# A change to a kernel

A Trainium2 kernel in raw Bass. Each change is traced through the code before it is run; then its result is given, and at the end why.

## The inputs

From the reference program:

~~~python
D_MODEL = 2048
BATCH = 1
SEQ = 256
DEPTH = 2
MEM_LEN = 256
HEAD_DIM = 128
MIX_W = D_MODEL
MEM_HEADS = 4
MEM_W = MEM_HEADS * HEAD_DIM
POOL_W = MIX_W - MEM_W
POOL_WINDOWS = (2, 4, 8, 16)
POOL_GROUPS = len(POOL_WINDOWS)
POOL_GC = POOL_W // POOL_GROUPS
NSA_W = MIX_W - MEM_W
NSA_HEADS = NSA_W // HEAD_DIM
NSA_KV_HEADS = 4
NSA_GROUP = NSA_HEADS // NSA_KV_HEADS
NSA_KV_W = NSA_KV_HEADS * HEAD_DIM
CMP_LEN = 32
CMP_STRIDE = 16
CMP_HID = 256
SEL_LEN = 64
SEL_TOPK = 16
WINDOW = 512
Q_CHUNK = 32
ROT_DIM = HEAD_DIM // 4
ROPE_THETA = 500000.0
NORM_EPS = 1e-6
FORCE_SCORE = 1e4
NEG_INF = -1e30
DEPTH_2 = 1
CHUNK = 64
Q_BLOCK = 128
HEAD_DIM_2 = 64
N_HEADS_DIFF = D_MODEL // (4 * HEAD_DIM_2)
N_HEADS_SB = D_MODEL // (4 * HEAD_DIM_2)
N_HEADS_CH = D_MODEL // (4 * HEAD_DIM_2)
DIFF_WIDTH = N_HEADS_DIFF * 2 * HEAD_DIM_2
SB_WIDTH = N_HEADS_SB * HEAD_DIM_2
CH_WIDTH = N_HEADS_CH * HEAD_DIM_2
MIX_WIDTH = DIFF_WIDTH + SB_WIDTH + CH_WIDTH
LEFT_CHUNKS = 8
def setup_inputs(seed=0):
    out = dict(first_inputs(seed))
    for name, value in second_inputs(seed + 1).items():
        if name != "x":
            out[name + "_2"] = value
    return out
def setup_inputs(seed=0):
    import zlib
    import numpy as np
    out = dict(_drawn_inputs(seed))
    spreads = {}
    factors = {'mem_norm_g': 8.0,
     'kv_norm_g': 5.76,
     'lambda_q2_2': 8.0,
     'lambda_k2_2': 7.136,
     'diff_subln_2': 2.77,
     'sb_norm_2': 2.828,
     'ch_norm_2': 2.772,
     'conv_b_2': 7.008,
     'cmp_pe': 5.885,
     'lambda_q1_2': 64.0,
     'lambda_k1_2': 8.0,
     'ffn_norm_2': 3.381}
    for name, (base, spread) in spreads.items():
        noise = np.random.default_rng([zlib.crc32(name.encode()), seed]).standard_normal(out[name].shape)
        drawn = base * np.exp(spread * noise) if base else spread * noise
        out[name] = jnp.asarray(drawn.astype(out[name].dtype))
    for name, factor in factors.items():
        out[name] = (out[name] * factor).astype(out[name].dtype)
    return out
~~~

## The kernel

This version passes the check below. Parts that the changes do not touch are left out, as marked.

~~~python
from contextlib import ExitStack
import math
import numpy as np
import concourse.bass as bass
from concourse import mybir
F32 = mybir.dt.float32
F32R = mybir.dt.float32r
I32 = mybir.dt.int32
BF16 = mybir.dt.bfloat16
ALU = mybir.AluOpType
ACT = mybir.ActivationFunctionType
AX = mybir.AxisListType
D = 2048
T = 256
# ... lines 15 to 17 left out
NR = 3
UWP = UW + 64
SHIFT = 8
# ... lines 21 to 48 left out
def constants():
# ... lines 50 to 74 left out
    half = 16
    inv = np.power(np.float32(500000.0), -np.arange(half, dtype=np.float32) * np.float32(2.0) / np.float32(32)).astype(np.float32)
    put("inv", np.concatenate([inv, inv])[:, None])
    put("sgn", np.where(a < 16, -1.0, 1.0)[:, None])
    return c
EPV = (1e-6, 1e-5, 1e-12)
SCALE = float(np.float32(128 ** -0.5))
# ... lines 82 to 88 stand in the diff
MPIECE = [(0, 0), (256, 128), (128, 256), (384, 384)]
NORM = {n: i for i, n in enumerate(("mem_c", "x_c", "kv", "kv_c", "eff", "eff_c", "eff_a", "ffn"))}
HEAD = {"mem0": 0, "nsa": 4, "mem1": 16}
YAT = {"mem0": 0, "pool": 4, "nsa": 16, "mem1": 28, "ch": 32, "sb": 36, "diff": 40}
ZAT = {t: i for i, t in enumerate([("zm", 0, j) for j in range(4)] + [("z", j) for j in range(12)]
                                  + [("zq", j) for j in range(12)] + [("zm", 1, j) for j in range(4)])}
def mem_piece(j):
    return [f"l_mem{n}" for n, (a, b) in enumerate(MEMP) if a <= j < b][0]
# ... lines 97 to 99 left out
    for _ in range(2):
# ... lines 101 to 114 left out
    def wait_ge(self, name, value):
        if self.met.get(name, 0) < value:
            self.e.wait_ge(self.sems[name], value)
            self.met[name] = value
# ... lines 119 to 133 left out
    for _ in range(n):
        yield
    yield from steps
class Plan:
    def __init__(self, A):
        self.A = A
        self.units, self.end, self.bank, self.out, self.half, self.zb = [], {}, {}, {}, {}, []
# ... lines 141 to 143 left out
    def unit(self, ap, n, shift=0):
        self.units.append((ap, n, shift))
    def take(self, tile):
        self.bank[tile] = ("g", self.takes % 2)
        self.takes += 1
    def close(self, tile, by="out"):
        self.end[tile] = len(self.units)
# ... lines 151 to 192 left out
    def down(self, hv):
# ... lines 194 to 215 left out
def plan(A):
    P = Plan(A)
# ... lines 218 to 242 left out
    P.between = P.compress()
# ... lines 244 to 251 left out
    for _ in P.between:
# ... lines 253 to 277 left out
    for hv in range(2):
        first = 22 * hv
        if hv == 0:
            P.group([(n, j) for j in range(2) for n in ("wg", "wu")], "gu")
            first = 2
# ... lines 283 to 287 left out
class Memory:
    def __init__(self, nc, ctx):
        def alloc(stack, name, shape, dt=F32):
            return stack.enter_context(nc.sbuf_tensor("s_" + name, shape, dt))
        def fix(name, shape, dt=F32):
            return alloc(ctx, name, shape, dt)
        self.ST = fix("stage", [128, NS, UW])
# ... lines 295 to 297 left out
        self.WH, self.WL = self.W[:, :, 0, :], self.W[:, :, 1, :]
        self.X = fix("x", [128, KT, T])
# ... lines 300 to 311 left out
        self.EPS = fix("eps", [128, 4])
# ... lines 313 to 322 left out
        self.PSS = ctx.enter_context(nc.psum_tensor("pss", [128, 2, 512], F32))
        self.PST = ctx.enter_context(nc.psum_tensor("pst", [128, 2, 512], F32))
        self.PSO = [ctx.enter_context(nc.psum_tensor(f"pso{i}", [128, 512], F32)) for i in range(2)]
# ... lines 326 to 358 left out
        self.VCMP = alloc(l1, "vcmp", [128, 4, 128])
# ... lines 360 to 370 left out
        self.PCS = alloc(l1p, "pcs", [128, 2, 3, 4, 32])
# ... lines 372 to 397 left out
        ff = ExitStack()
        self.HID = alloc(ff, "hid", [128, 2, 22, T], F32R)
        self.GG = [alloc(ff, f"gg{i}", [128, T]) for i in range(2)]
        self.CV = [alloc(ff, f"cv{i}", [128, T]) for i in range(2)]
        self.UU = [alloc(ff, f"uu{i}", [128, T]) for i in range(2)]
        self.HH = [alloc(ff, f"hh{i}", [128, T]) for i in range(2)]
# ... lines 404 to 410 stand in the diff
        ff.close()
        all_.close()
    def con(self, n, w, rows=128):
# ... lines 414 to 422 left out
    def weights(self, c, part, n, shift):
        if n == KT * 36:
            return self.gate_weights(c % NR)[:, :, 36 * part:36 * part + 36]
        return self.W[:, c % NR, part, shift:shift + n]
    def staged(self, c, n):
        s = self.ST[:, c % NS, 0:n]
        return s.rearrange("p (k c) -> p k c", k=KT) if n == KT * 36 else s
    def hid(self, part):
        return self.HT[:, part, :, :].rearrange("p a (h n) -> p a h n", h=4)[:, :, :, 0:16]
    def product(self, bank):
# ... lines 433 to 438 stand in the diff
    return slice(512 * n, 512 * n + 512)
def both(R):
    return lambda k: (R[:, 0, k, :], R[:, :, k, :], R[:, 1, k, :])
def tensor_program(e, S, P, M):
    w, side, done = Waits(e, S), Side(), [0]
    held = {}
    ident, ones = M.con("ident", 128), M.ONE[:, :]
    def vacant(*banks):
        for b in banks:
            if b in held:
                w.wait_ge(*held[b])
    def unit():
        done[0] += 1
        side.tick()
    def three(o, wh, wl, x, first, last):
        xh, xl = x
        e.matmul(o, wh, xh, start=first, stop=False)
        e.matmul(o, wh, xl, start=False, stop=False)
        return e.matmul(o, wl, xh, start=False, stop=last)
    def ready(name, base=0):
        return lambda k: w.wait_ge(name + "l", base + k + 1)
    def b_unit(o, nk, k0, first, last, x, ready, mw=128):
        c = done[0]
        r = c % NR
        if c:
            w.wait_ge("wl", c + 1)
        for kk in range(nk):
            ws = slice(kk * mw, kk * mw + mw)
            ready(k0 + kk)
            xh, xx, _ = x(k0 + kk)
            begin, end = first and kk == 0, last and kk == nk - 1
            e.matmul(o, M.WH[:, r, ws], xx, start=begin, stop=False)
            m = e.matmul(o[:, T:2 * T], M.WL[:, r, ws], xh, start=False, stop=end)
        m.then_inc(S["units"], 1)
    def tile(t, x, ready, sizes=(8, 8), k0=0, mw=128):
        bank = P.bank[t]
        vacant(bank)
        held[bank] = P.out[t]
        k = k0
        for n, nk in enumerate(sizes):
            b_unit(M.product(bank)[0:mw, :], nk, k, n == 0, n == len(sizes) - 1, x, ready, mw)
            k += nk
# ... lines 481 to 495 stand in the diff
            for k, p, n in steps:
                ws = slice(128 * n, 128 * n + 128)
                if k == 0:
                    vacant(P.bank[tiles[p]])
                    held[P.bank[tiles[p]]] = P.out[tiles[p]]
                if u in (0, 6, 7) or p == 0:
# ... lines 502 to 512 stand in the diff
                hook()
            unit()
    def pair(t, x, ready):
        banks = [P.bank[t, i] for i in range(2)]
        vacant(banks[0])
        for u in range(8):
            c = done[0]
            r = c % NR
            w.wait_ge("wl", c + 1)
            steps = [(kk, i) for i in range(2) for kk in range(2)] if u in (0, 7) else [(kk, i) for kk in range(2) for i in range(2)]
            for n, (kk, i) in enumerate(steps):
# ... lines 524 to 527 left out
                xh, _, xl = x(k)
                ts, ws = slice(128 * i, 128 * i + 128), slice(SHIFT + 512 * kk, SHIFT + 512 * kk + 512)
# ... lines 530 to 533 left out
                if u == 7 and n == 1:
                    m.then_inc(S["half"], 1)
# ... lines 536 to 539 left out
    def residual(name, x, ready, order=(0, 1), early=4, sizes=(8, 8)):
# ... lines 541 to 546 left out
    def down(hv):
        x, there = both(M.HID), ready("hid", 22 * hv)
        def products(n, u, r, steps):
            for kk, t in steps:
                k = 2 * u + kk
                there(k)
                xh, _, xl = x(k)
                ts, ws = slice(128 * t, 128 * t + 128), slice(SHIFT + 512 * kk, SHIFT + 512 * kk + 512)
                o = down_bank(M, n, t)
                e.matmul(o, xh[:, ts], M.WH[:, r, ws], start=(k == 0), stop=False)
                e.matmul(o, xh[:, ts], M.WL[:, r, ws], start=False, stop=False)
                m = e.matmul(o, xl[:, ts], M.WH[:, r, ws], start=False, stop=(k == 21))
# ... lines 559 to 564 stand in the diff
                held["st"[n % 2], t] = ("added", 2 * (4 * hv + n) + t + 1)
            apart = 8 if hv and n == 3 else 11
            for u in range(apart):
                w.wait_ge("wl", done[0] + 1)
                products(n, u, done[0] % NR, [(kk, t) for kk in range(2) for t in range(2)]).then_inc(S["units"], 1)
                unit()
            c = done[0]
# ... lines 572 to 580 stand in the diff
                for _ in range(4):
                    yield
                vacant(("t", t))
                w.wait_ge(*P.out["wo2", 4 * q + 3])
                for j in range(4):
                    m = e.transpose(M.PST[:, t, 128 * j:128 * j + 128], M.X[:, 4 * q + j, 128 * t:128 * t + 128], ident)
                m.then_inc(S["flip"], 1)
                held["t", t] = ("flat", 2 * q + t + 1)
# ... lines 589 to 610 left out
    def token_rows(n, ticks):
        for _ in range(ticks):
# ... lines 613 to 615 left out
        w.wait_ge("eps", 5)
# ... lines 617 to 621 left out
    def lam():
        for _ in range(14):
# ... lines 624 to 626 left out
        e.matmul(M.PSO[0][:, 0:2], ones[0:64, :], M.LAM[:, 4:6], start=True, stop=True).then_inc(S["lam_mm"], 1)
# ... lines 628 to 641 left out
        for _ in range(4):
# ... lines 643 to 654 left out
    def pool_group(g):
        for i in range(3):
            tile(("z", 3 * g + i), H0, ready("h0"))
        for a, nt in ((0, 2), (2, 1)):
# ... lines 659 to 662 left out
            for i in range(a, a + nt):
                bank = ("t", 0) if i == 2 else ("o", i)
                o = M.PST[:, 0, 0:T] if i == 2 else M.PSO[i][:, 0:T]
                vacant(bank)
                for k in range(3):
                    ws = slice(((i - a) * 3 + k) * 128, ((i - a) * 3 + k + 1) * 128)
# ... lines 669 to 679 left out
    def compress():
        for v in range(2):
# ... lines 682 to 684 left out
            for m in range(8):
# ... lines 686 to 690 left out
                for i in range(4):
                    ws = slice(i * 256, i * 256 + 256)
# ... lines 693 to 713 left out
            for k in range(2):
                ws = slice(k * 128, k * 128 + 128)
# ... lines 716 to 727 left out
    def gate_tile():
        bank = P.bank["gate"]
        vacant(bank)
        held[bank] = P.out["gate"]
# ... lines 732 to 748 left out
        for _ in range(8):
# ... lines 750 to 785 left out
        for _ in range(4):
# ... lines 787 to 827 left out
        for _ in range(5 if p == 3 else 4):
# ... lines 829 to 865 left out
        for _ in range(7):
# ... lines 867 to 893 left out
    def diff_head(h):
# ... lines 895 to 907 left out
        for _ in range(5):
# ... lines 909 to 920 left out
        vacant(("o", n % 2))
        ob, vs = M.PSO[n % 2], slice(h * 128, h * 128 + 128)
        e.matmul(ob[:, 0:T], M.VA[:, 0, vs], M.PT2[:, 0:256], start=True, stop=False)
        e.matmul(ob[:, 128:T], M.VA[:, 1, vs], M.PT2[:, 256:384], start=False, stop=True).then_inc(S["l2_o"], 1)
        held["o", n % 2] = ("y_w", YAT["diff"] + h + 1)
        yield
# ... lines 927 to 932 stand in the diff
    side.start(token_rows("x_c", 13))
    group([("mk", 1, j) for j in range(4)], Y, ready("m1"))
# ... lines 935 to 1013 left out
    for hv in range(2):
        first = 22 * hv
        if hv == 0:
            group([(n, j) for j in range(2) for n in ("wg", "wu")], Y, ready("hf"), ffn_hook)
            side.start(flips())
            first = 2
# ... lines 1020 to 1024 left out
def scalar_program(e, S, P, M):
    w, side, done = Waits(e, S), Side(), [0]
    def split():
        c = done[0]
        if c >= NTOT:
            return
        done[0] += 1
        _, n, shift = P.units[c]
        w.wait_ge(f"st{c % NS}", 16 * (c // NS + 1))
        if c >= NR:
            w.wait_ge("units", c - NR + 1)
        e.activation(M.weights(c, 0, n, shift), M.staged(c, n), ACT.Copy).then_inc(S["wh"], 1)
    def nxt(n=1):
        for _ in range(n):
# ... lines 1039 to 1042 left out
    def high(R, j, src, gain, name):
        e.activation(R[:, 0, j, :], src, ACT.Copy, scale=gain).then_inc(S[name + "h"], 1)
    def rsqrt(n, dst, src, eps):
        i = NORM[n]
        w.wait_ge("nr_mm", i + 1)
        e.activation(dst, src, ACT.Ln, scale=1.0 / D, bias=M.EPS[:, eps:eps + 1]).then_inc(S["nr_act"], 1)
        w.wait_ge("nr_act", 2 * i + 1)
        e.activation(dst, dst, ACT.Exp, scale=-0.5).then_inc(S["nr_act"], 1)
# ... lines 1051 to 1054 left out
    def v_tile(t, dst, rc):
        w.wait_ge("units", P.end[t, 1])
        e.activation(dst, M.product(P.bank[t, 1])[:, :], ACT.Copy, scale=M.RC[rc][:, 1:2]).then_inc(S["out_act"], 1)
# ... lines 1058 to 1062 left out
    def put_y(y, R, j):
        w.wait_ge("y_w", y + 1)
        e.activation(R[:, 0, j, :], M.YT[y % 2][:, :], ACT.Copy).then_inc(S["y_hi"], 1)
    def silu(*t):
        i = ZAT[t]
        yield
        w.wait_ge(*P.out[t])
        if i >= 2:
            w.wait_ge("z_d", i - 1)
# ... lines 1072 to 1081 stand in the diff
    def mem1():
        for j in range(KT):
            high(M.RY, j, M.MEM[:, j, :], M.vec("mg1", j), "m1")
            yield
    def token_norm(n, rc, ticks):
        i = NORM[n]
        for _ in range(ticks):
# ... lines 1089 to 1099 left out
        w.wait_ge("eps", 5)
        w.wait_ge("csm", i + 1)
        e.activation(M.RC[rc][:, :], M.CSM[:, i, :], ACT.Ln, scale=1.0 / D, bias=M.EPS[:, 0:1]).then_inc(S["nr_act"], 1)
        w.wait_ge("nr_act", 2 * i + 1)
        e.activation(M.RC[rc][:, :], M.RC[rc][:, :], ACT.Exp, scale=-0.5).then_inc(S["nr_act"], 1)
        for _ in range(4):
            yield
        w.wait_ge("nr_mm", i + 1)
        e.activation(M.RB[i][:, :], M.PSO[i % 2][:, 0:T], ACT.Copy).then_inc(S["nr_rb"], 1)
    def x_high():
        w.wait_ge("units", P.end[("mv", 0), 1])
# ... lines 1111 to 1114 left out
    def setup():
        for _ in range(6):
# ... lines 1117 to 1119 left out
        for _ in range(6):
# ... lines 1121 to 1127 left out
        e.activation(M.LV[:, 0:2], M.PSO[0][:, 0:2], ACT.Exp).then_inc(S["lam_act"], 1)
    def mem_head(l, j):
# ... lines 1130 to 1137 left out
        for i in range(2):
            x = e.activation(src[:, i * T:i * T + T], M.PSS[:, j % 2, i * T:i * T + T], ACT.Exp,
                             bias=sv[:, 4 + i:5 + i], accum_out=sv[:, 8 + i:9 + i])
        x.then_inc(S["at_ex"], 1)
        for _ in range(3):
# ... lines 1143 to 1146 left out
        e.activation(pt[j % 2][:, 0:512], M.PST[:, 0, :], ACT.Copy).then_inc(S["at_pt"], 1)
# ... lines 1148 to 1249 left out
        for _ in range(3):
# ... lines 1251 to 1254 left out
        for _ in range(3):
# ... lines 1256 to 1281 left out
        e.activation(r, r, ACT.Exp, scale=-0.5).then_inc(S["hn_act"], 1)
# ... lines 1283 to 1291 left out
        for _ in range(4 if p == 3 else 3):
# ... lines 1293 to 1305 left out
    def sb_pair(p):
# ... lines 1307 to 1325 left out
        e.activation(M.CU[:, 0, :, :], sc[:, :, :], ACT.Copy).then_inc(S["sb_act"], 1)
# ... lines 1327 to 1329 left out
        e.activation(s2[:, :, :], s2[:, :, :], ACT.Exp).then_inc(S["sb_exp"], 1)
# ... lines 1331 to 1338 left out
    def diff_head(h):
# ... lines 1340 to 1350 left out
        for _ in range(4):
# ... lines 1352 to 1354 left out
        e.activation(M.PT2[:, 0:384], M.PST[:, 0, 0:384], ACT.Copy).then_inc(S["l2_pt"], 1)
# ... lines 1356 to 1365 left out
    def hidden(j):
        i, hv = j % 22, j // 22
# ... lines 1368 to 1371 left out
        e.activation(M.CV[j % 2][:, :], M.GG[j % 2][:, :], ACT.Identity, scale=M.vec("cw2", j), bias=M.vec("cb", j)).then_inc(S["ff_c"], 1)
# ... lines 1373 to 1379 left out
        w.wait_ge("units", P.end["wo2", KT - 1] if hv == 0 else P.end["wd", 0, 3])
        e.activation(M.HID[:, 0, i, :], M.HH[j % 2][:, :], ACT.Copy).then_inc(S["hidh"], 1)
    def flips():
        for q in range(4):
            for t in range(2):
# ... lines 1385 to 1387 left out
                e.activation(M.OT[:, t, block(q)], M.PST[:, t, :], ACT.Copy).then_inc(S["flat"], 1)
    def square_out(n, t):
        w.wait_ge("added", 2 * (4 + n) + t + 1)
# ... lines 1391 to 1396 stand in the diff
            square_out(n, t)
    def scale_out(n, t):
        w.wait_ge("xg", 2 * n + t + 1)
        src = M.OT[:, t, block(n)]
        e.activation(src, src, ACT.Copy, scale=M.FR[:, t:t + 1]).then_inc(S["f_act"], 1)
# ... lines 1402 to 1410 left out
    for half, name in enumerate(("st_a", "st0")):
        ws = slice(512 * half, 512 * half + 512)
        e.dma_start(M.ST[:, 0, ws], P.units[0][0][:, ws]).then_inc(S[name], 16)
# ... lines 1414 to 1425 stand in the diff
    side.start(token_norm("mem_c", 0, 9))
    for j in range(6, KT, 2):
        mem0(j)
# ... lines 1429 to 1451 left out
    def post_kv(j):
        w.wait_ge(*P.out["wo0", j])
        w.wait_ge("units", P.end["z", 11])
# ... lines 1455 to 1460 left out
    w.wait_ge("units", P.end["wo0", KT - 1])
# ... lines 1462 to 1487 left out
    def post_c(j):
        w.wait_ge(*P.out["wo1", j])
        w.wait_ge("gfa", 1)
        w.wait_ge("units", P.end["zm", 1, 3])
# ... lines 1492 to 1497 left out
        e.activation(M.PSQ[j % 2][:, :], M.X[:, j, :], ACT.Square).then_inc(S["sqp"], 1)
        e.activation(M.ZT[j % 2][:, :], M.X[:, j, :], ACT.Square, scale=M.vec("fing", j)).then_inc(S["sqg"], 1)
# ... lines 1500 to 1518 left out
    def post_f(j):
        w.wait_ge(*P.out["wo2", j])
        w.wait_ge("units", P.end["ka", 7])
        high(M.RY, j, M.X[:, j, :], M.vec("ffng", j), "hf")
    residual("wo2", post_f, early=12)
    for hv in range(2):
        first = 22 * hv
        if hv == 0:
# ... lines 1527 to 1533 left out
            first = 2
        for j in range(first, 22 * hv + 22):
# ... lines 1536 to 1538 left out
        for n in range(4):
            nxt(11)
            if hv and n == 0:
                tables()
# ... lines 1543 to 1558 stand in the diff
    if k < 12:
        return ("l2_o", 5 + (k - 4) // 2) if k % 2 else ("sb_lo", (k - 4) // 2 + 1)
    return "l2_tr", k - 12 + 5
def vector_program(e, S, P, M):
    w, side, done, chained = Waits(e, S), Side(), [0], [0]
    def split():
        c = done[0]
        if c >= NTOT:
            return
        done[0] += 1
        _, n, shift = P.units[c]
        w.wait_ge("wh", c + 1)
        e.tensor_tensor(M.weights(c, 1, n, shift), M.staged(c, n), M.weights(c, 0, n, shift), ALU.subtract).then_inc(S["wl"], 1)
    def nxt(n=1):
        for _ in range(n):
# ... lines 1574 to 1580 left out
    def low(R, j, src, gain, name):
        w.wait_ge(name + "h", j + 1)
        e.scalar_tensor_tensor(R[:, 1, j, :], src, gain, R[:, 0, j, :].bitcast(F32), ALU.mult, ALU.subtract).then_inc(S[name + "l"], 1)
    def refine(n, r, src, tmp, add):
        i = NORM[n]
        w.wait_ge("nr_act", 2 * i + 2)
        e.scalar_tensor_tensor(tmp, src, add, r, ALU.add, ALU.mult).then_inc(S["nr_dve"], 1)
        w.wait_ge("nr_dve", 3 * i + 1)
        e.scalar_tensor_tensor(tmp, tmp, -0.5 / D, r, ALU.mult, ALU.mult).then_inc(S["nr_dve"], 1)
        w.wait_ge("nr_dve", 3 * i + 2)
        e.scalar_tensor_tensor(r, tmp, 1.5, r, ALU.add, ALU.mult).then_inc(S["nr_dve"], 1)
# ... lines 1592 to 1597 left out
    def whole(t):
        w.wait_ge("units", P.end[t])
# ... lines 1600 to 1602 left out
    def scaled(t, dst, scale, rb, rows=128):
# ... lines 1604 to 1607 left out
        else:
            e.scalar_tensor_tensor(dst, dst, scale, M.RB[rb][0:rows, :], ALU.mult, ALU.mult).then_inc(S["out"], 1)
    def tiles(name, n, dst, scale, rb):
# ... lines 1611 to 1614 left out
    def v_pair(t, dst, rc, n, ahead=2):
        nxt(8 - ahead)
        normed(n)
        w.wait_ge("half", P.half[t])
        e.tensor_scalar(dst, M.product(P.bank[t, 0])[:, :], M.RC[rc][:, 0:1], None, ALU.mult).then_inc(S["out"], 1)
# ... lines 1620 to 1624 left out
    def silu(*t):
# ... lines 1626 to 1633 left out
        e.scalar_tensor_tensor(dst[:, :], M.ET[i % 2][:, :], 1.0, M.ZT[i % 2][:, :], ALU.add, ALU.mult).then_inc(S["z_d"], 1)
# ... lines 1635 to 1642 left out
    def mem0(j):
        low(M.RH, j, M.MEM[:, j, :], M.vec("mg0", j), "m0")
    def mem1():
# ... lines 1646 to 1655 stand in the diff
            yield
        w.wait_ge("sqt", 2 * i + 2)
        e.tensor_reduce(M.CSM[:, i, :], M.CSQ[:, i, :, :], AX.X, ALU.add).then_inc(S["csm"], 1)
        yield
        yield
        refine(n, M.RC[rc][:, :], M.CSM[:, i, :], M.CW[:, 0:2], EPV[0] * D)
# ... lines 1662 to 1670 left out
        for _ in range(5):
# ... lines 1672 to 1739 left out
        for _ in range(3):
# ... lines 1741 to 1769 left out
    def add(t, j):
# ... lines 1771 to 1800 left out
    def rope(r, x2, cos, sin, n, wd, rr, made, by="rp"):
# ... lines 1802 to 1807 left out
        e.tensor_tensor(rr, rr, sin.unsqueeze(1).broadcast_to([32, n, wd]), ALU.mult).then_inc(S[by + "_m"], 1)
        e.tensor_tensor(x2, x2, cos.unsqueeze(1).broadcast_to([32, n, wd]), ALU.mult).then_inc(S[by + "_m"], 1)
        yield
        w.wait_ge(by + "_m", 2 * r + 2)
        e.tensor_tensor(x2, x2, rr, ALU.add).then_inc(S[by + "_c"], 1)
# ... lines 1813 to 1823 left out
    def compress():
# ... lines 1825 to 1838 left out
        for v in range(2):
# ... lines 1840 to 1846 left out
            w.wait_ge("units", P.end["cw1", v])
            w.wait_ge("z_d", 16)
            e.tensor_reduce(M.ZT[v][:, :], M.PST[:, 0, :].rearrange("p (s t) -> p t s", s=2), AX.X, ALU.add).then_inc(S["hsum"], 1)
# ... lines 1850 to 1858 left out
            e.tensor_tensor(hs, M.PSS[:, 0, 0:128], he, ALU.mult).then_inc(S["hcs"], 1)
# ... lines 1860 to 1862 left out
            e.tensor_tensor(M.hid(1), hs.rearrange("p (a h n) -> p a h n", a=2, h=4), M.hid(0).bitcast(F32), ALU.subtract).then_inc(S["htl"], 1)
            yield
            if v == 0:
                zb(1, 1)
            w.wait_ge("units", P.end["cw2", v])
# ... lines 1868 to 1874 stand in the diff
                x.then_inc(S["cmp"], 1)
            split()
            if v == 0:
# ... lines 1878 to 1887 left out
    def cmp_softmax():
# ... lines 1889 to 1904 left out
        chain(e.tensor_reduce(st, cv[:, :, :, 0:15], AX.X, ALU.add))
# ... lines 1906 to 1908 left out
        w.wait_ge("gts", 1)
        chain(e.tensor_tensor(st, st, M.GT[:, :, 0:36:3], ALU.mult))
        for t in range(2):
# ... lines 1912 to 1918 stand in the diff
        x.then_inc(S["pcs"], 1)
    def nsa_head(h):
        n = HEAD["nsa"] + h
# ... lines 1922 to 1925 left out
        maxima(n, M.PSS, "at_mx")
# ... lines 1927 to 1933 left out
        for _ in range(4):
# ... lines 1935 to 1937 left out
        e.tensor_tensor(put(YAT["nsa"] + h), M.PSO[h % 2][:, 0:T], M.ZS1[h % 4][:, :], ALU.mult).then_inc(S["y_w"], 1)
    def eff_norms():
# ... lines 1940 to 1946 left out
        for j in range(KT):
            w.wait_ge("hcl", j + 1)
            e.scalar_tensor_tensor(M.X[:, j, :], M.X[:, j, :], M.vec("fing", j), M.RB[0][:, :], ALU.mult, ALU.mult).then_inc(S["x2"], 1)
            yield
    def finish_head(n, gain, const):
# ... lines 1952 to 1956 left out
        e.scalar_tensor_tensor(put(YAT["ch"] + n), M.PSO[n % 2][:, 0:T], gain, r, ALU.mult, ALU.mult).then_inc(S["y_w"], 1)
    def ch_pair(p):
# ... lines 1959 to 1965 left out
        e.tensor_tensor(sc[:, :, 128:384], M.PSS[:, :, 128:384], bt, ALU.add).then_inc(S["ch_bias"], 1)
# ... lines 1967 to 1973 left out
        for _ in range(7 if p == 3 else 6):
            yield
        finish_head(p, M.vec("chn", p), 1.0)
    def sb_pair(p):
# ... lines 1978 to 1985 left out
        e.tensor_tensor(s2[:, :, :], z, neg, ALU.add).then_inc(S["sb_neg"], 1)
        for _ in range(4):
# ... lines 1988 to 1990 left out
        e.scalar_tensor_tensor(sc[:, :, :], s2[:, :, :], 0.0, sc[:, :, :], ALU.max, ALU.add).then_inc(S["sb_max"], 1)
# ... lines 1992 to 1995 left out
        e.tensor_tensor(s2[:, :, :], s2[:, :, :], M.PST[:, :, 0:384], ALU.subtract).then_inc(S["sb_log"], 1)
        for _ in range(5):
# ... lines 1998 to 2020 left out
        for _ in range(4 if h == 7 else 6):
            yield
        finish_head(8 + h, M.vec("subln", 0), 1.0 - LAM0)
    def hidden(j):
# ... lines 2025 to 2028 left out
        e.scalar_tensor_tensor(cv[:, 1:T], gg[:, 0:T - 1], M.vec("cw1", j), cv[:, 1:T], ALU.mult, ALU.add).then_inc(S["ff_v"], 1)
        w.wait_ge("ff_v", 2 * j + 1)
        e.scalar_tensor_tensor(cv[:, 2:T], gg[:, 0:T - 2], M.vec("cw0", j), cv[:, 2:T], ALU.mult, ALU.add).then_inc(S["ff_v"], 1)
# ... lines 2032 to 2034 left out
        w.wait_ge(*P.out["wu", j])
        if j >= 2:
# ... lines 2037 to 2048 stand in the diff
    side.start(mem_norm())
    for j in range(6, KT, 2):
# ... lines 2051 to 2161 left out
        for c, (n, scale) in enumerate((("qa", 0.125), ("ka", None))):
# ... lines 2163 to 2166 left out
    def post_f(j):
        low(M.RY, j, M.X[:, j, :], M.vec("ffng", j), "hf")
# ... lines 2169 to 2171 left out
    def add_down(hv, n, t):
        w.wait_ge(*down_done(P, hv, n, t))
        if hv:
            w.wait_ge("added", 2 * n + t + 1)
        else:
# ... lines 2177 to 2200 stand in the diff
        scaled(("wg", j), M.GG[j % 2][:, :], None, 0)
        side.start(hidden(j))
    def wu(j):
# ... lines 2204 to 2206 left out
    for hv in range(2):
        first = 22 * hv
        if hv == 0:
# ... lines 2210 to 2217 left out
            first = 2
        for j in range(first, 22 * hv + 22):
# ... lines 2220 to 2222 left out
            wu(j)
            nxt()
        for n in range(4):
# ... lines 2226 to 2235 stand in the diff
    def ticks(n):
        for _ in range(n):
            side.tick()
# ... lines 2239 to 2244 left out
    def square(acc, j, src, name):
# ... lines 2246 to 2253 left out
        e.tensor_tensor(acc, acc, b, ALU.add).then_inc(S[name], 1)
    def normalize(pieces, name):
        for ap, scale in pieces:
            x = e.tensor_scalar(ap, ap, scale, None, ALU.mult)
        x.then_inc(S[name], 1)
    def put_y(y, R, j):
        w.wait_ge("y_hi", y + 1)
        e.tensor_tensor(R[:, 1, j, :], M.YT[y % 2][:, :], R[:, 0, j, :].bitcast(F32), ALU.subtract).then_inc(S["y_lo"], 1)
# ... lines 2262 to 2269 left out
        for _ in range(4):
            yield
        put_y(YAT[f"mem{l}"] + j, (M.RY, M.RH)[l], 12 + j)
    def windows(g):
# ... lines 2274 to 2291 left out
        e.tensor_tensor(dst[:, :, :], dst[:, :, :], ub[:, :, :], ALU.subtract).then_inc(S["win"], 1)
    def rp_split(g):
        w.wait_ge("rph", g + 1)
        w.wait_ge("win", g + 1)
        e.tensor_tensor(M.RP[g % 2][:, 1, :, :], M.PP[(1, 0, 1, 0)[g]][:, :, :], M.RP[g % 2][:, 0, :, :].bitcast(F32), ALU.subtract).then_inc(S["rpl"], 1)
# ... lines 2297 to 2306 left out
        for _ in range(5):
# ... lines 2308 to 2310 left out
        for _ in range(5):
# ... lines 2312 to 2341 left out
        for _ in range(4 if p == 3 else 3):
            yield
        square_parts(p)
        for _ in range(4):
# ... lines 2346 to 2349 left out
        for _ in range(6):
# ... lines 2351 to 2353 left out
        for _ in range(3):
            yield
        square_parts(4 + p)
        for _ in range(4):
# ... lines 2358 to 2366 left out
        for _ in range(4):
            yield
        square_parts(8 + h)
        for _ in range(1 if h == 7 else 4):
            yield
        put_y(YAT["diff"] + h, M.RH, h)
    def hidden(j):
        i = j % 22
        for _ in range(5):
            yield
        w.wait_ge("hidh", j + 1)
        e.tensor_tensor(M.HID[:, 1, i, :], M.HH[j % 2][:, :], M.HID[:, 0, i, :].bitcast(F32), ALU.subtract).then_inc(S["hidl"], 1)
# ... lines 2379 to 2388 left out
    e.memset(M.ONE[:, :], 1.0).then_inc(S["eps"], 1)
    for i in range(3):
        e.memset(M.EPS[:, i:i + 1], EPV[i]).then_inc(S["eps"], 1)
    e.memset(M.OEPS[:, :], EPV[0]).then_inc(S["eps"], 1)
# ... lines 2393 to 2412 left out
    def post_kv(j):
        w.wait_ge(*P.out["wo0", j])
        square(M.ACC[0][:, :], j, M.X[:, j, :], "sqk")
    residual(post_kv)
    ticks(8)
    w.wait_ge("units", P.end["wo0", KT - 1])
# ... lines 2419 to 2425 stand in the diff
    ticks(24)
# ... lines 2427 to 2433 stand in the diff
        side.start(nsa_head(h))
    for j in range(4):
        ticks(2)
        side.start(mem_head(1, j))
    def post_c(j):
        for acc, src, made, name in ((M.ACC[0], M.PSQ, "sqp", "sqc1"), (M.ACC[1], M.ZT, "sqg", "sqc2")):
# ... lines 2440 to 2442 left out
            else:
                w.wait_ge(name, j)
                e.tensor_tensor(acc[:, :], acc[:, :], src[j % 2][:, :], ALU.add).then_inc(S[name], 1)
# ... lines 2446 to 2463 left out
    for hv in range(2):
        first = 22 * hv
        if hv == 0:
# ... lines 2467 to 2470 left out
            first = 2
        for j in range(first, 22 * hv + 22):
# ... lines 2473 to 2475 left out
        for n in range(4):
            ticks(11)
            if hv and n < 3:
                for t in range(2):
                    w.wait_ge("sqx", 2 * n + t + 1)
# ... lines 2481 to 2486 stand in the diff
    def weights():
        c = issued[0]
        if c >= NTOT:
            return
        issued[0] += 1
        ap, n, _ = P.units[c]
        if c >= NS:
            w.wait_ge("wl", c - NS + 1)
        e.dma_start(M.ST[:, c % NS, 0:n], ap).then_inc(S[f"st{c % NS}"], 16)
    def memory(n):
        a, b = MEMP[n]
        e.dma_start(M.MEM[:, a:b, :], A["mem"][:, a:b, :]).then_inc(S[f"l_mem{n}"], 16)
    def weight_units(n):
# ... lines 2500 to 2515 stand in the diff
    weight_units(2)
    e.dma_start(M.PI[:, :], A["pos"]).then_inc(S["l_pos"], 16)
    e.dma_start(M.LAM[:, 0:4], A["lam"]).then_inc(S["l_lam"], 16)
    for g in range(4):
        e.dma_start(M.X[:, 4 * g:4 * g + 4, :], A["x"][:, 4 * g:4 * g + 4, :]).then_inc(S[f"l_x{g}"], 16)
        weight_units(2)
    w.wait_ge("sqt", 2)
    e.dma_start(M.TM[:, :, :], A["xt"]).then_inc(S["l_tm1"], 16)
    while issued[0] < P.end["wo1", KT - 1] + 9:
        weights()
# ... lines 2526 to 2529 left out
    while issued[0] < P.end["wo2", KT - 1] + 12:
        weights()
    w.wait_ge("units", P.end["wo2", KT - 1])
# ... lines 2533 to 2543 stand in the diff
        assert len(P.units) == NTOT, len(P.units)
        S = Sems(nc, ctx)
        M = Memory(nc, ctx)
        block = ctx.enter_context(nc.Block())
        @block.tensor
        def _(e):
            tensor_program(e, S, P, M)
        @block.scalar
# ... lines 2552 to 2637 left out
~~~

## The check

Each version is built for the chip and then run in the instruction-level simulator with its race detector on. The run must end, and the outputs must be finite and agree with the reference within bounds. A version can fail by a data race, a semaphore race, a deadlock, NaN or inf, wrong values, a read of memory that it has not written, or a refusal by the build. The simulator fills memory that was never written with NaN and refuses most reads of bytes that still belong to an earlier tile.

## Change 1, to the kernel above

~~~diff
--- before.py
+++ after.py
@@ -82,7 +82,7 @@
 LAM0 = 0.8 - 0.6 * math.exp(-0.3 * 0)
 BIG = 12582912.0
 TAU = 2 * math.pi
-MEMP = ((0, 1), (1, 2), (2, 4), (4, 8), (8, 12), (12, 16))
+MEMP = ((0, 1), (1, 2), (2, 4), (4, 6), (6, 8), (8, 12), (12, 16))
 HALVES = [(i + 16) % 32 for i in range(32)]
 CSEG = [(0, 128), (128, 384)]
 CPIECE = [(0, 0), (128, 128), (256, 256)]
@@ -404,7 +404,8 @@
         self.OT = alloc(ff, "ot", [128, 2, D])
         self.FG = alloc(ff, "fg", [128, D])
         self.JK = [alloc(ff, f"jk{i}", [128, 512]) for i in range(2)]
-        self.SS = alloc(ff, "ss", [128, 2, 4])
+        self.SS = alloc(ff, "ss", [128, 2, 5])
+        self.FB = alloc(ff, "fb", [128, 2])
         self.FS = alloc(ff, "fs", [128, 2])
         self.FR = alloc(ff, "fr", [128, 2])
         self.FW = alloc(ff, "fw", [128, 2])
@@ -433,6 +434,8 @@
         return self.PSG[bank[1]] if bank[0] == "g" else self.PST[:, bank[1], :]
 def down_bank(M, n, t):
     return (M.PSS, M.PST)[n % 2][:, t, :]
+def last_bank(M):
+    return M.PSS[:, 0, 0:256]
 def down_done(P, hv, n, t):
     return ("units", P.end["wd", hv, n]) if t else ("down", 4 * hv + n + 1)
 def block(n):
@@ -481,15 +484,34 @@
             if n == len(sizes) - 1:
                 assert done[0] + 1 == P.end[t], t
             unit()
+    def first_unit(tiles, x, ready):
+        for t in tiles:
+            held[P.bank[t]] = P.out[t]
+        for k in range(2):
+            xh, xx, _ = x(k)
+            ready(k)
+            w.wait_ge(("wh_a", "wh")[k], 1)
+            for n in range(4):
+                ws = slice(512 * k + 128 * n, 512 * k + 128 * n + 128)
+                e.matmul(M.product(P.bank[tiles[n]])[:, :], M.WH[:, 0, ws], xx, start=k == 0, stop=False)
+            w.wait_ge(("wl_a", "wl")[k], 1)
+            for n in range(4):
+                ws = slice(512 * k + 128 * n, 512 * k + 128 * n + 128)
+                m = e.matmul(M.product(P.bank[tiles[n]])[:, T:2 * T], M.WL[:, 0, ws], xh, start=False, stop=False)
+        m.then_inc(S["units"], 1)
     def group(tiles, x, ready, hook=None):
         for u in range(8):
             c = done[0]
             r = c % NR
-            if c:
+            if c == 0:
+                first_unit(tiles, x, ready)
+                unit()
+                continue
+            if c > 1:
                 w.wait_ge("wl", c + 1)
             if u >= 6:
                 steps = [(12 + n % 4, 2 * u - 12 + n // 4, n) for n in range(8)]
-            elif u or not c:
+            elif u:
                 steps = [(2 * u + n // 4, n % 4, n) for n in range(8)]
             else:
                 steps = [(kk, p, 4 * kk + p) for p in (2, 3, 0, 1) for kk in range(2)]
@@ -502,11 +524,9 @@
                     ready(k)
                 o = M.product(P.bank[tiles[p]])
                 xh, xx, _ = x(k)
-                if c == 0:
-                    w.wait_ge("wh" if n >= 4 else "wh_a", 1)
+                if c == 1:
+                    w.wait_ge(*(("wl", 2) if n >= 4 else ("wl_a", 2)))
                 e.matmul(o[:, :], M.WH[:, r, ws], xx, start=k == 0, stop=False)
-                if c == 0:
-                    w.wait_ge("wl" if n >= 4 else "wl_a", 1)
                 m = e.matmul(o[:, T:2 * T], M.WL[:, r, ws], xh, start=False, stop=k == 15)
             m.then_inc(S["units"], 1)
             if hook is not None and u == 3:
@@ -559,6 +579,25 @@
                 if k == 21 and t == 0:
                     m.then_inc(S["down"], 1)
             return m
+        def last_columns(c):
+            for h in range(2):
+                if h:
+                    vacant(("s", 0))
+                o = last_bank(M) if h else down_bank(M, 3, 1)[:, 0:256]
+                for u in range(8, 11):
+                    r = (c + u - 8) % NR
+                    for kk in range(2):
+                        k = 2 * u + kk
+                        xh, _, xl = x(k)
+                        ws = slice(SHIFT + 512 * kk + 256 * h, SHIFT + 512 * kk + 256 * h + 256)
+                        e.matmul(o, xh[:, 128:256], M.WH[:, r, ws], start=h == 1 and k == 16, stop=False)
+                        e.matmul(o, xh[:, 128:256], M.WL[:, r, ws], start=False, stop=False)
+                        m = e.matmul(o, xl[:, 128:256], M.WH[:, r, ws], start=False, stop=k == 21)
+                    if h:
+                        m.then_inc(S["units"], 1)
+                        unit()
+                if not h:
+                    m.then_inc(S["down"], 1)
         for n in range(4):
             for t in range(2):
                 vacant(("st"[n % 2], t))
@@ -572,9 +611,8 @@
             for u in range(apart, 11):
                 w.wait_ge("wl", c + u - apart + 1)
                 products(n, u, (c + u - apart) % NR, [(0, 0), (1, 0)])
-            for u in range(apart, 11):
-                products(n, u, (c + u - apart) % NR, [(0, 1), (1, 1)]).then_inc(S["units"], 1)
-                unit()
+            if apart < 11:
+                last_columns(c)
     def flips():
         for q in range(4):
             for t in range(2):
@@ -927,6 +965,9 @@
         head_norm(n, M.ONR[:, :], 128)
     H, Y = both(M.RH), both(M.RY)
     H0 = H
+    w.wait_ge("eps", 1)
+    for n in range(11):
+        e.matmul(M.PSO[0][:, 0:128], ones, ones, start=True, stop=True)
     side.start(token_rows("mem_c", 15))
     group([("mk", 0, j) for j in range(4)], H, ready("m0"))
     pair(("mv", 0), H, ready("m0"))
@@ -1072,10 +1113,10 @@
         if i >= 16:
             w.wait_ge("htl", 2)
         e.activation(M.ET[i % 2][:, :], M.ZT[i % 2][:, :], ACT.Tanh).then_inc(S["z_t"], 1)
-    def first(half):
-        done[0], ws = 1, slice(512 * half, 512 * half + 512)
-        w.wait_ge(("st_a", "st0")[half], 16)
-        e.activation(M.WH[:, 0, ws], M.ST[:, 0, ws], ACT.Copy).then_inc(S[("wh_a", "wh")[half]], 1)
+    def first(c, half):
+        done[0], ws = c + 1, slice(512 * half, 512 * half + 512)
+        w.wait_ge((("st_a", "st0"), ("st_b", "st1"))[c][half], 16)
+        e.activation(M.WH[:, c, ws], M.ST[:, c, ws], ACT.Copy).then_inc(S[("wh_a", "wh")[half]], 1)
     def mem0(j):
         w.wait_ge(mem_piece(j), 16)
         high(M.RH, j, M.MEM[:, j, :], M.vec("mg0", j), "m0")
@@ -1391,6 +1432,18 @@
         if n:
             w.wait_ge("sqx", 2 * n + t - 1)
         e.activation(M.JK[t][:, :], M.OT[:, t, block(n)], ACT.Square, accum_out=M.SS[:, t, n:n + 1]).then_inc(S["sqx"], 1)
+    def square_last(h):
+        c = slice(1536 + 256 * h, 1792 + 256 * h)
+        w.wait_ge("added", 16 + h)
+        w.wait_ge("sqx", 6)
+        e.activation(M.JK[1][:, 256 * h:256 * h + 256], M.OT[:, 1, c], ACT.Square, accum_out=M.SS[:, 1, 3 + h:4 + h]).then_inc(S["sqx"], 1)
+    def root(t):
+        r = M.FR[:, t:t + 1]
+        w.wait_ge("f_dve", 6 * t + 3)
+        w.wait_ge("sqx", 7 + 2 * t)
+        e.activation(r, M.SS[:, t, 3 + t:4 + t], ACT.Ln, scale=1.0 / D, bias=M.FB[:, t:t + 1]).then_inc(S["f_act"], 1)
+        w.wait_ge("f_act", 4 * t + 1)
+        e.activation(r, r, ACT.Exp, scale=-0.5).then_inc(S["f_act"], 1)
     def squares(n):
         for t in range(2):
             yield
@@ -1414,12 +1467,13 @@
     tables()
     w.wait_ge("l_vec0", 16)
     mem0(0)
-    first(0)
+    first(0, 0)
     mem0(1)
-    first(1)
+    first(0, 1)
+    first(1, 0)
     mem0(2)
+    first(1, 1)
     mem0(3)
-    split()
     mem0(4)
     mem0(5)
     split()
@@ -1543,16 +1597,17 @@
             if hv and n < 3:
                 side.start(squares(n))
     side.drain()
-    for t in range(2):
-        square_out(3, t)
-        w.wait_ge("f_dve", 6 * t + 1)
-        r = M.FR[:, t:t + 1]
-        e.activation(r, M.FS[:, t:t + 1], ACT.Ln, scale=1.0 / D, bias=M.EPS[:, 0:1]).then_inc(S["f_act"], 1)
-        w.wait_ge("f_act", 4 * t + 1)
-        e.activation(r, r, ACT.Exp, scale=-0.5).then_inc(S["f_act"], 1)
-        w.wait_ge("f_dve", 6 * t + 4)
-        for n in range(2):
-            scale_out(n, t)
+    square_out(3, 0)
+    root(0)
+    square_last(0)
+    w.wait_ge("f_dve", 6)
+    scale_out(2, 0)
+    scale_out(1, 0)
+    square_last(1)
+    root(1)
+    w.wait_ge("f_dve", 13)
+    scale_out(2, 1)
+    scale_out(1, 1)
 def sc2_left(k):
     if k < 4:
         return "l2_tr", k + 1
@@ -1646,10 +1701,10 @@
         for j in range(KT):
             low(M.RY, j, M.MEM[:, j, :], M.vec("mg1", j), "m1")
             yield
-    def first(half):
-        done[0], ws = 1, slice(512 * half, 512 * half + 512)
-        w.wait_ge(("wh_a", "wh")[half], 1)
-        e.tensor_tensor(M.WL[:, 0, ws], M.ST[:, 0, ws], M.WH[:, 0, ws], ALU.subtract).then_inc(S[("wl_a", "wl")[half]], 1)
+    def first(c, half):
+        done[0], ws = c + 1, slice(512 * half, 512 * half + 512)
+        w.wait_ge(("wh_a", "wh")[half], c + 1)
+        e.tensor_tensor(M.WL[:, c, ws], M.ST[:, c, ws], M.WH[:, c, ws], ALU.subtract).then_inc(S[("wl_a", "wl")[half]], 1)
     def token_norm(n, rc, ticks):
         i = NORM[n]
         for _ in range(ticks):
@@ -1868,7 +1923,7 @@
             if v == 0:
                 e.tensor_copy(M.KCMP[:, :, :].rearrange("p h n -> p (h n)"), M.PSO[0][:, 0:128]).then_inc(S["cmp"], 1)
             else:
-                w.wait_ge("vz", 1)
+                w.wait_ge("zz", 5)
                 for g in range(4):
                     ps = slice(32 * g, 32 * g + 15)
                     x = e.tensor_copy(M.VCMP[ps, g, :], M.PSO[0][ps, 0:128])
@@ -1912,7 +1967,7 @@
             c01 = M.con("c01", 32)[:, t * 16:t * 16 + 15].unsqueeze(1).broadcast_to([128, 12, 15])
             chain(e.tensor_tensor(cv[:, t, :, 0:15], cv[:, t, :, 0:15], c01, ALU.mult))
         link()
-        w.wait_ge("pz", 1)
+        w.wait_ge("zz", 6)
         for t in range(2):
             for r in range(3):
                 x = e.tensor_tensor(M.PCS[:, t, r, :, 0:15], cv[:, t, r:12:3, 0:15], st[:, t, r:12:3].unsqueeze(2).broadcast_to([128, 4, 15]), ALU.mult)
@@ -2037,12 +2092,13 @@
             w.wait_ge("hidl", j - 1)
         e.tensor_tensor(M.HH[j % 2][:, :], M.UU[j % 2][:, :], cv[:, :], ALU.mult).then_inc(S["ff_h"], 1)
     mem0(0)
-    first(0)
+    first(0, 0)
     mem0(1)
-    first(1)
+    first(0, 1)
+    first(1, 0)
     mem0(2)
+    first(1, 1)
     mem0(3)
-    split()
     mem0(4)
     mem0(5)
     split()
@@ -2177,24 +2233,51 @@
             w.wait_ge("flat", 2 * n + t + 1)
         x = M.OT[:, t, block(n)]
         e.tensor_tensor(x, down_bank(M, n, t), x, ALU.add).then_inc(S["added"], 1)
-    def finish(t):
-        w.wait_ge("sqx", 6 + t + 1)
-        e.tensor_reduce(M.FS[:, t:t + 1], M.SS[:, t, :], AX.X, ALU.add).then_inc(S["f_dve"], 1)
+    def add_last(h):
+        if h:
+            w.wait_ge("units", P.end["wd", 1, 3])
+            w.wait_ge("added", 16)
+            x, o = M.OT[:, 1, 1792:2048], last_bank(M)
+        else:
+            w.wait_ge("down", 9)
+            w.wait_ge("added", 8)
+            x, o = M.OT[:, 1, 1536:2048], down_bank(M, 3, 1)
+        e.tensor_tensor(x, o, x, ALU.add).then_inc(S["added"], 1)
+    def before_last(t):
+        s = M.FS[:, t:t + 1]
+        w.wait_ge("sqx", 5 + 3 * t)
+        e.tensor_reduce(s, M.SS[:, t, 0:3 + t], AX.X, ALU.add).then_inc(S["f_dve"], 1)
+        w.wait_ge("f_dve", 6 * t + 1)
+        e.tensor_scalar(s, s, EPV[0] * D, None, ALU.add).then_inc(S["f_dve"], 1)
+        w.wait_ge("f_dve", 6 * t + 2)
+        e.tensor_scalar(M.FB[:, t:t + 1], s, 1.0 / D, None, ALU.mult).then_inc(S["f_dve"], 1)
+    def refine_last(t):
         s, r, v = M.FS[:, t:t + 1], M.FR[:, t:t + 1], M.FW[:, t:t + 1]
         w.wait_ge("f_act", 4 * t + 2)
-        w.wait_ge("f_dve", 6 * t + 1)
-        e.scalar_tensor_tensor(v, s, EPV[0] * D, r, ALU.add, ALU.mult).then_inc(S["f_dve"], 1)
-        w.wait_ge("f_dve", 6 * t + 2)
+        e.scalar_tensor_tensor(v, M.SS[:, t, 3 + t:4 + t], s, r, ALU.add, ALU.mult).then_inc(S["f_dve"], 1)
+        w.wait_ge("f_dve", 7 * t + 4)
         e.scalar_tensor_tensor(v, v, -0.5 / D, r, ALU.mult, ALU.mult).then_inc(S["f_dve"], 1)
-        w.wait_ge("f_dve", 6 * t + 3)
+        w.wait_ge("f_dve", 7 * t + 5)
         e.scalar_tensor_tensor(r, v, 1.5, r, ALU.add, ALU.mult).then_inc(S["f_dve"], 1)
-        w.wait_ge("f_dve", 6 * t + 4)
+        w.wait_ge("f_dve", 7 * t + 6)
         w.wait_ge("l_con3", 32)
-        x = M.OT[:, t, block(3)]
-        e.scalar_tensor_tensor(x, x, r, M.FG[:, block(3)], ALU.mult, ALU.mult).then_inc(S["f_dve"], 1)
-        w.wait_ge("xg", 4 + t + 1)
-        x = M.OT[:, t, block(2)]
-        e.tensor_scalar(x, x, r, None, ALU.mult).then_inc(S["f_dve"], 1)
+    def scale_last(t, a, b):
+        x = M.OT[:, t, a:b]
+        return e.scalar_tensor_tensor(x, x, M.FR[:, t:t + 1], M.FG[:, a:b], ALU.mult, ALU.mult).then_inc(S["f_dve"], 1)
+    def finish():
+        add_last(0)
+        refine_last(0)
+        before_last(1)
+        add_last(1)
+        w.wait_ge("f_dve", 10)
+        scale_last(0, 1536, 2048)
+        refine_last(1)
+        scale_last(1, 1792, 2048)
+        w.wait_ge("xg", 7)
+        x = M.OT[:, 1, 1536:1792]
+        e.tensor_scalar(x, x, M.FR[:, 1:2], None, ALU.mult).then_inc(S["f_dve"], 1)
+        x = M.OT[:, 1, 0:512]
+        e.tensor_scalar(x, x, M.FR[:, 1:2], None, ALU.mult).then_inc(S["f_dve"], 1)
     def wg(j):
         if j >= 2:
             w.wait_ge("ff_v", 2 * j - 2)
@@ -2226,10 +2309,13 @@
             nxt(11)
             if hv and n == 3:
                 side.drain()
-            for t in range(2):
-                add_down(hv, n, t)
-                if hv and n == 3:
-                    finish(t)
+            if hv and n == 3:
+                before_last(0)
+                add_down(hv, n, 0)
+                finish()
+            else:
+                for t in range(2):
+                    add_down(hv, n, t)
 def pool_program(e, S, P, M):
     w, side, chained = Waits(e, S), Side(), [0]
     tick = side.tick
@@ -2419,7 +2505,7 @@
     for i in range(3):
         e.memset(M.ZB[i][:, :, :].bitcast(F32), 0.0).then_inc(S["zz"], 1)
     e.memset(M.HT[:, :, :, :].bitcast(F32), 0.0).then_inc(S["zz"], 1)
-    e.memset(M.VCMP[:, :, :], 0.0).then_inc(S["vz"], 1)
+    e.memset(M.VCMP[:, :, :], 0.0).then_inc(S["zz"], 1)
     ticks(8)
     ticks(32)
     side.drain()
@@ -2427,7 +2513,7 @@
     tick()
     ticks(4)
     w.wait_ge("cmp", 2)
-    e.memset(M.PCS[:, :, :, :, :], 0.0).then_inc(S["pz"], 1)
+    e.memset(M.PCS[:, :, :, :, :], 0.0).then_inc(S["zz"], 1)
     ticks(4)
     for h in range(12):
         ticks(2)
@@ -2481,6 +2567,13 @@
                     w.wait_ge("l_con3", 32)
                     x = M.OT[:, t, block(n)]
                     e.tensor_tensor(x, x, M.FG[:, block(n)], ALU.mult).then_inc(S["xg"], 1)
+    w.wait_ge("f_dve", 6)
+    w.wait_ge("xg", 1)
+    x = M.OT[:, 0, block(0)]
+    e.tensor_scalar(x, x, M.FR[:, 0:1], None, ALU.mult).then_inc(S["f_pool"], 1)
+    w.wait_ge("sqx", 8)
+    x = M.OT[:, 1, 1536:1792]
+    e.tensor_tensor(x, x, M.FG[:, 1536:1792], ALU.mult).then_inc(S["xg"], 1)
     side.drain()
 def sync_program(e, S, P, M, A, out):
     w, issued = Waits(e, S), [1]
@@ -2500,16 +2593,23 @@
         for _ in range(n):
             weights()
     e.dma_start(M.V[:, 0:16], A["vec"][:, 0:16]).then_inc(S["l_vec0"], 16)
-    for n in range(3):
-        memory(n)
+    memory(0)
+    memory(1)
+    for half, name in enumerate(("st_b", "st1")):
+        ws = slice(512 * half, 512 * half + 512)
+        e.dma_start(M.ST[:, 1, ws], P.units[1][0][:, ws]).then_inc(S[name], 16)
+        issued[0] = 2
+    memory(2)
     weights()
     memory(3)
     weights()
     memory(4)
+    memory(5)
     weights()
-    memory(5)
+    memory(6)
+    weights()
     e.dma_start(M.V[:, 16:NVEC], A["vec"][:, 16:NVEC]).then_inc(S["l_vec"], 16)
-    weight_units(4)
+    weight_units(2)
     e.dma_start(M.C[:, :], A["con"]).then_inc(S["l_con"], 16)
     weights()
     e.dma_start(M.TM[:, :, :], A["memt"]).then_inc(S["l_tm0"], 16)
@@ -2533,11 +2633,21 @@
     e.dma_start(M.FG[:, :], A["fg"]).then_inc(S["l_con3"], 16)
     while issued[0] < NTOT:
         weights()
-    for t in range(2):
-        for n, name, i in ((3, "f_dve", 6 * t + 5), (0, "f_act", 4 * t + 3), (2, "f_dve", 6 * t + 6), (1, "f_act", 4 * t + 4)):
-            w.wait_ge(name, i)
-            e.dma_start(out[t, :, block(n)], M.OT[:, t, block(n)]).then_inc(S["stored"], 16)
-    w.wait_ge("stored", 128)
+    def store(t, a, b):
+        e.dma_start(out[t, :, a:b], M.OT[:, t, a:b]).then_inc(S["stored"], 16)
+    w.wait_ge("f_act", 3)
+    w.wait_ge("f_dve", 10)
+    store(0, 1024, 2048)
+    w.wait_ge("f_act", 4)
+    w.wait_ge("f_pool", 1)
+    store(0, 0, 1024)
+    w.wait_ge("f_act", 7)
+    w.wait_ge("f_dve", 15)
+    store(1, 1024, 2048)
+    w.wait_ge("f_act", 8)
+    w.wait_ge("f_dve", 16)
+    store(1, 0, 1024)
+    w.wait_ge("stored", 64)
 def program(nc, A, out):
     with ExitStack() as ctx:
         P = plan(A)
~~~

### Trace

1. The hunks, in order.
- `MEMP` goes from six pieces to seven; `mem_piece` yields `l_mem0..l_mem6`.
- `SS` widens to `[128, 2, 5]` and `FB [128, 2]` is added, about 16 bytes per partition in the feed-forward stack.
- `last_bank` is `PSS[:, 0, 0:256]`.
- `first_unit` and `group`: unit 0 is issued in new order; unit 1 waits on `wl_a`/`wl` at 2.
- `last_columns` replaces the deferred t=1 products of the last down block; it touches PST bank 1, PSS bank 0, `down`, `units`.
- Eleven matmuls on `PSO[0]` follow `eps` 1.
- Scalar and vector `first(c, half)` now also cover unit 1.
- Scalar gains `square_last` and `root`, and its tail is reordered over `sqx`, `f_dve`, `f_act`.
- `vz` and `pz` become `zz` 5 and 6.
- Vector: `finish` is rebuilt from `add_last`, `before_last`, `refine_last`, `scale_last`.
- Pool: one scaling on `f_pool`, one more `xg`.
- Sync: unit 1 is loaded in halves on `st_b`/`st1`; there are four stores, ending at `stored` 64.

2. Memory pieces. Sync issues `memory(0)` to `memory(6)`, each incrementing its own `l_mem{n}`. Piece 3 is (4, 6), piece 4 is (6, 8). `mem0(j)` waits for `mem_piece(j)`, so every column is loaded before its read.

3. Unit 1 in halves. Sync writes `ST[:, 1, 0:512]` with `st_b` and 512:1024 with `st1`, 16 each, then sets `issued[0] = 2`. Scalar `first(1, 0)` waits `st_b` 16 and makes `wh_a` 2; `first(1, 1)` makes `wh` 2. Vector waits `c + 1` = 2 on each and makes `wl_a` 2 and `wl` 2. `done[0]` becomes 2, so the next `split()` works on unit 2, waits `wh` 3 and makes `wl` 3. A later unit in slot 1 waits `st1` at 32: one increment of 16 here and one from its own load, which agrees.

4. Does TensorE read unit 1 early? For c = 1, n = 0..3 waits `wl_a` 2 and reads columns 0 to 511; n = 4..7 waits `wl` 2 and reads 512 to 1023. Each low part is made after its high part, so the single wait covers both. Unit 2 waits `wl` 3.

5. `first_unit`. At k = 0 four matmuls with `start=True` cover 512 columns in four banks. The low-weight matmuls then add to 256:512 and k = 1 accumulates. Each bank holds one group, so clearing its bits harms no other. The last matmul increments `units`, and TensorE matmuls complete in program order, so `units` 1 covers all sixteen.

6. Added PSO matmuls. `ones` is `M.ONE`, written by the Pool memset whose increment makes `eps` 1. They overwrite `PSO[0]` before its later users on TensorE, and nothing reads their result.

7. `zz`. Pool increments three times for `ZB`, once for `HT` (4), once for `VCMP` (5), later once for `PCS` (6). Vector waits 5 and 6 and so sees the right memsets.

8. `last_columns`. For hv = 1, n = 3, `apart` is 8. Units 0 to 7 do both t. The t=0 products of units 8 to 10 finish at `down` 8. Then h = 0 finishes columns 0:256 in PST bank 1 and makes `down` 9. h = 1 first waits for `("s", 0)`, held at `added` 13, which is block 2's t=0 addition. It then starts a fresh sum over k 16 to 21 in PSS bank 0 and increments `units` three times. `add_last(0)` waits `down` 9 and adds all 512 columns of PST bank 1, whose right half holds k 0 to 15. `add_last(1)` adds the rest to 1792:2048. The arithmetic is complete, and the vector read and TensorE write are in different banks.

9. `added` and `sqx`. hv = 0 gives `added` 8; hv = 1 blocks 0 to 2 give 14; `add_down(1, 3, 0)` gives 15; `add_last(0)` gives 16; `add_last(1)` gives 17. `square_out(3, 0)` waits 15, and `square_last(h)` waits 16 and 17. `sqx` reaches 6 from blocks 0 to 2, then 7, 8 and 9. `before_last(0)` waits 5, so `SS[:, 0, 0:3]` is complete. `before_last(1)` waits 8, so `SS[:, 1, 0:4]` is complete.

10. `f_dve`, counted from the first visible increment. `before_last(0)` has three incrementing instructions: the reduce 1, the add 2, the `FB` write 3. Its own waits are 1 and 2, and `root(0)` waits 3: agreed. `root(0)` makes `f_act` 1 and 2. `refine_last(0)` waits `f_act` 2, makes 4, waits 4, makes 5, waits 5, makes 6, waits 6. The start from zero thus fits every constant.

11. Next is `before_last(1)`. It waits `sqx` 8, made by `square_last(0)`, which needs `added` 16 from the earlier `add_last(0)`: reachable. Its reduce makes `f_dve` 7, the wait is 7, the add makes 8, the wait is 8, and the `FB` write makes 9. `root(1)` waits 6 + 3 = 9, confirming that this write is the ninth. `add_last(1)` increments only `added`.

12. Then vector executes `w.wait_ge("f_dve", 10)`. Is anything left that could make the tenth? The next increment in the vector program is `scale_last(0, 1536, 2048)`, placed after the wait. Later counts say the same: `refine_last(1)` waits 7 + 4 = 11 after its own first instruction, so its predecessor `scale_last(0, ...)` must be number 10. Sync's first store also waits `f_dve` 10 for exactly that scaling.

13. Could another engine supply it, or could `Waits` skip it? The printed tails of scalar, Pool and sync increment `sqx`, `f_act`, `f_pool`, `xg` and `stored`, never `f_dve`. The cache has met at most 8 on vector, so `met.get(name, 0) < value` holds and the wait is emitted. The removed code used 1 to 6 per t, also from zero, which speaks against a hidden increment. Vector is stuck at 9 while waiting for 10.

14. Who stops with it? Scalar can run `square_last(1)` and `root(1)` to `f_act` 6, then waits `f_dve` 13 for ever. Sync waits `f_dve` 10 before its first store. Pool needs only `f_dve` 6 and `sqx` 8, makes `f_pool` 1 and `xg` 7, and ends. No output is ever stored.

15. Remaining operands. Pool's scalings are SBUF only and follow refined `FR` at `f_dve` 6 and `square_last(0)` at `sqx` 8. `FB` as an activation bias is a `[128, 1]` operand written before `root`. Nothing here fails earlier.

16. Weighing. The one certain fault is the self-wait in `finish`: vector waits for its own tenth `f_dve` increment, which lies behind the wait, on every schedule. The early hunks and the `last_columns` banks show no race that comes first. The forecast is a hang at the tail of the kernel.

Verdict before the run: it deadlocks (chance of passing: 3 in 100).

### Result

The version deadlocked.

~~~text
DeadlockException: Deadlock detected!
simulate(): machine quiescent with 12 timeline(s) still parked — deadlock:
  Core 0: DVE waits for an instruction of its own.
  Core 0: DVE is stuck at I-19870 (TensorScalarPtr, kernel.py:2266): q_f_dve (Sem234) is 9 and must be >= 10. DVE I-19870 (TensorScalarPtr, kernel.py:2266) would add 1, but DVE is stuck at it; 6 more instructions would add to it.
  Core 0: PL is stuck at I-22050 (EventSemaphore, just after kernel.py:2576): barrier_Pool_Activation_PE_DVE_SP_gather (Sem96) is 1 and must be >= 4. ACT I-22041 (Drain, just after kernel.py:1454) would add 1, but comes 4 instructions after I-15709, where ACT is stuck; 2 more instructions would add to it.
  Core 0: SP is stuck at I-22025 (DMACopy, kernel.py:2637): q_f_dve (Sem234) is 9 and must be >= 10. DVE I-19870 (TensorScal
~~~

## Trying a fix

Step 12 found this: q_f_dve is 9, DVE I-19870 is the first scaling in `finish`, and it must see 10 before adding its own 1. SP is parked behind the same count. The repair must wait for 9, the `FB` write, keeping every later constant.

~~~diff
--- before.py
+++ after.py
@@ -2270,5 +2270,5 @@
         before_last(1)
         add_last(1)
-        w.wait_ge("f_dve", 10)
+        w.wait_ge("f_dve", 9)
         scale_last(0, 1536, 2048)
         refine_last(1)
~~~

Nine increments precede the wait, so it passes. The scaling makes 10, `refine_last(1)` makes 11 to 13, and the last three scalings make 14 to 16, which fits the waits of 11, 12, 13, 15 and 16. `FR` for t=0 was already awaited at 6. The risk is a race or wrong value in the tail that never ran; the printed operands are ordered through `f_act`, `sqx` and `xg`, so a pass is likely. Chance of passing: 90 in 100.

The patched version passed the check.

The run confirms that a count of 9 lets the tail finish with right outputs; the patched version was not run on a chip. The fault is cured, with slightly more order than needed: `scale_last(0, 1536, 2048)` does not read `FB`. So "The repair must wait for 9" is false, since by the printed lines no wait on `f_dve` is needed there.

## Why change 1 failed

A queue cannot pass a wait that only an instruction behind it can meet; the rule comes from code and message. Before the change, each wait of `finish` on `f_dve` asked only for increments that stood ahead of it. The scaling's operands were already covered: `FR` by `f_dve` 6, `FG` by `l_con3`, and `OT` by `added` 16 and `sqx` 8. A chip would hang too (not run): the Trainium skill's "Debugging Trainium Hangs" names unsatisfiable semaphore waits as a cause.

The trace in hindsight. Step 12 decided it, with steps 10 and 11 supplying the count.

Step 14 says "Pool needs only `f_dve` 6 and `sqx` 8"; Pool's printed tail also has `w.wait_ge("xg", 1)`, met by Pool's own earlier increments, so the outcome is unchanged. Its "and ends" holds for Pool's printed program only: the message shows Pool parked just after it, at a barrier that not all the other engines have reached.

Step 13's claim that no other engine increments `f_dve` rested on printed tails. The message supports it: it says that DVE waits for an instruction of its own, and its six further increments match in number the later ones in `finish`, though it does not name their engine. Step 6's "nothing reads their result" rested partly on left-out lines; the patched version, which keeps those matmuls, supports it in the simulator only.

To carry over. When a tail is reordered and its semaphore constants are rewritten, number every increment in program order and check that each engine's wait on a semaphore that it alone increments asks for no more than the instructions before it supply.
